# A change to a kernel

A Trainium2 kernel in raw Bass. Each change is traced through the code before it is run; then its result is given, and at the end why.

## The inputs

From the reference program:

~~~python
D_MODEL = 1024
BATCH = 1
SEQ = 512
DEPTH = 2
MIX_WIDTH = D_MODEL // 2
RET_HEADS = 4
RET_V_DIM = MIX_WIDTH // RET_HEADS
RET_QK_DIM = RET_V_DIM // 2
RET_CHUNK = 128
SC_WIDTH = MIX_WIDTH
SC_KERNEL = 3
CF_WIDTH = MIX_WIDTH
CF_KERNEL = 31
N_BRANCH = 3
D_FF = int(round(8 * D_MODEL / 3 / 256)) * 256
FFN_KERNEL = 3
ROPE_BASE = 10000.0
EPS = 1e-6
IN_SIZES = [RET_HEADS * RET_QK_DIM, RET_HEADS * RET_QK_DIM, MIX_WIDTH, MIX_WIDTH,
            SC_WIDTH, SC_WIDTH, SC_WIDTH, CF_WIDTH, CF_WIDTH, N_BRANCH * D_MODEL]
IN_WIDTH = sum(IN_SIZES)
CHUNK = 64
GM_WIDTH = 1024
GM_GROUPS = 4
GM_BLOCK = 128
MLA_HEADS = 8
MLA_NOPE = 128
MLA_ROPE = 64
MLA_VDIM = 128
MLA_QK_DIM = MLA_NOPE + MLA_ROPE
MLA_Q_RANK = 384
MLA_KV_RANK = 256
MLA_WIDTH = MLA_HEADS * MLA_VDIM
ROPE_THETA = 10000.0
Q_BLOCK = 128
LRU_WIDTH = 1280
LRU_BLOCKS = 16
LRU_BW = LRU_WIDTH // LRU_BLOCKS
LRU_C = 8.0
CONV_W = 4
N_IN = sum(IN_SIZES_2)
_drawn_inputs = setup_inputs
def setup_inputs(seed=0):
    out = dict(first_inputs(seed))
    for name, value in second_inputs(seed + 1).items():
        if name != "x":
            out[name + "_2"] = value
    return out
def setup_inputs(seed=0):
    import zlib
    import numpy as np
    out = dict(_drawn_inputs(seed))
    spreads = {}
    factors = {'cf_ln_b': 6.903,
     'pre_norm_g_2': 3.065,
     'gm_ln_g_2': 8.0,
     'gm_ln_b_2': 8.0,
     'gm_bs_2': 7.64,
     'mla_q_norm_g_2': 8.0,
     'mla_kv_norm_g_2': 8.0,
     'lru_conv_b_2': 22.772,
     'lru_b_a_2': 64.0,
     'lru_b_x_2': 64.0,
     'post_norm_g_2': 4.797}
    for name, (base, spread) in spreads.items():
        noise = np.random.default_rng([zlib.crc32(name.encode()), seed]).standard_normal(out[name].shape)
        drawn = base * np.exp(spread * noise) if base else spread * noise
        out[name] = __import__('jax').numpy.asarray(drawn.astype(out[name].dtype))
    for name, factor in factors.items():
        out[name] = (out[name] * factor).astype(out[name].dtype)
    return out
~~~

## The kernel

This version passes the check below. Parts that the changes do not touch are left out, as marked.

~~~python
from contextlib import ExitStack
import concourse.bass as bass
import numpy as np
from concourse import mybir
F32 = mybir.dt.float32
F32R = mybir.dt.float32r
ALU = mybir.AluOpType
ACT = mybir.ActivationFunctionType
AX_X = mybir.AxisListType.X
P = 128
S = 512
NT = S // P
# ... lines 13 to 67 left out
        A, L = "w_in_2", l + 2
# ... lines 69 to 124 left out
    at, out = 0, {}
# ... lines 126 to 162 left out
    def up(self, *events):
        self.n += self.step
        for e in events:
            Signal.value[e] = (self.sem, self.n)
        return self.sem, self.step
def at(*event):
    return Signal.value.get(event, (None, 0))
# ... lines 170 to 173 left out
    def wait_ge(self, sem, value):
        pass
class Waits:
    def __init__(self, e):
        self.e, self.past = e, {}
    def wait_ge(self, sem, value):
        assert sem is not None and value > 0, "a wait for what nothing signals"
        if self.past.get(id(sem), 0) < value:
            self.past[id(sem)] = value
            self.e.wait_ge(sem, value)
class Banks:
    def __init__(self):
        self.turn, self.held, self.tile, self.of = 0, set(), [None] * 8, {}
    def take(self, key, hold=False):
        while self.turn in self.held:
            self.turn = (self.turn + 1) % 8
        b = self.turn
        self.turn = (b + 1) % 8
        if hold:
            self.held.add(b)
        before, self.tile[b], self.of[key] = self.tile[b], key, b
        return b, before
    def let_go(self, key):
        self.held.discard(self.of[key])
    def take_from(self, key, old, hold=False):
# ... lines 199 to 201 left out
        before, self.tile[b], self.of[key] = self.tile[b], key, b
        return b, before
def put(table, first, items):
    for i, item in enumerate(items):
        table.setdefault(NAME[first] + i, []).extend(item)
# ... lines 207 to 226 left out
    return t
def beside():
    t = {}
# ... lines 230 to 236 stand in the diff
        put(t, f"{L}/ckv1", [[("n_squares", L, "q")], [("n_squares", L, "k")], [("n_root", L, "q")],
                             [("n_apply", L, "q"), ("n_root", L, "k")], [("n_apply", L, "k")]])
        put(t, f"{L}/prb_0", [[("layer_norm", L, i)] for i in range(4)])
# ... lines 240 to 243 left out
ROWS_T = {B: (24, (28, 29), (30, 31), 60) for B in (0, 1, 3)}
ROWS_T.update({B: (63, (60, 61), (67, 68), 62) for B in FFN})
ROWS_T.update({B: (32, (36, 37), (38, 39), 64) for B in (5, 6)})
# ... lines 247 to 252 left out
K_AT, QH_AT, QL_AT = (29, 30, 31, 68), (32, 33, 34, 35), (36, 37, 38, 39)
# ... lines 254 to 260 left out
def build(nc, x_in, wst, vec, cst, tab, gmb, gains_in, out):
    ctx = ExitStack()
    with ctx:
# ... lines 264 to 279 left out
        ident, ones = ct[:, 0, :], ct[:, 1, :]
# ... lines 281 to 287 left out
        def F(i, n=1):
            return view("f", F32, i * S, n * S)
        def R(i):
            return view("h", F32R, 0, 16 * S)[:, i * S:(i + 1) * S] if i < 16 else view("r", F32R, i * S, S)
# ... lines 292 to 298 left out
        def gain(B, norm, n):
            return F(ROWS_T[B][0], 4)[:, (2 * norm + n) * S:(2 * norm + n + 1) * S]
# ... lines 301 to 322 left out
        def vec1(L, name, n=0):
            return vt[:, L % 2, V1[name] + n:]
        def vec2(L, name, n=0):
# ... lines 326 to 328 left out
        group_done = Signal(sem("s_group_done"))
        hi_cut, lo_cut = (Signal(sem(n)) for n in ("s_hi_cut", "s_lo_cut"))
        act_tile, act_hi, act_square = (Signal(sem(n)) for n in ("s_act_tile", "s_act_hi", "s_act_square"))
        dve_tile, dve_lo, dve_tap, dve_col = (Signal(sem(n)) for n in ("s_dve_tile", "s_dve_lo", "s_dve_tap",
# ... lines 333 to 340 left out
        def landed(name):
            if name not in loads:
                loads[name] = sem(f"s_{name}")
            Signal.value[("landed", name)] = (loads[name], 16)
            return loads[name], 16
# ... lines 346 to 348 left out
        def bank(key):
            return ps[:, banks.of[key], :]
        def tensor(e, w):
            def take(key, hold=False):
                b, before = banks.take(key, hold)
                if before is not None:
                    w.wait_ge(*at("free", before))
                return ps[:, b, :]
            def take_from(key, old, hold=False):
                b, before = banks.take_from(key, old, hold)
                w.wait_ge(*at("free", before))
                return ps[:, b, :]
            def mm(o, a, b, start, stop):
                return e.matmul(o, a, b, start=start, stop=stop, skip_group_check=True)
# ... lines 363 to 375 left out
            def tile(name, xs, hold=False):
                slot(name)
                h, l = weights(name)
                o = take(name, hold)
                group(o, h, l, [k * P for k in range(len(xs))], xs).then_inc(
                    *group_done.up(("done", name), ("closed", NAME[name])))
            def slot(name):
                for step in BESIDE.get(NAME[name], ()):
                    small_step(*step)
            def columns(key, tiles, wait):
                o = take(key)
                w.wait_ge(*at("landed", "cst"))
# ... lines 388 to 391 left out
                last.then_inc(*group_done.up(("done", key)))
            def rows(key, r, c0, n, at_col, wait):
                o = take(key)
                w.wait_ge(*at("landed", "cst"))
# ... lines 396 to 399 left out
                last.then_inc(*group_done.up(("done", key)))
            def small_step(what, L=None, i=None, j=None):
                if what == "ret_turn":
                    o = take(("rt", L, i))
                    w.wait_ge(*at("landed", "cst"))
                    for n in range(NT):
                        w.wait_ge(*at("r_norm", L, i, n))
                        last = e.transpose(o[:, n * P:(n + 1) * P], F(40 + i)[:, n * P:(n + 1) * P], ident)
                    last.then_inc(*group_done.up(("done", ("rt", L, i))))
                elif what == "ln_centre":
                    o = take(("lnm", L))
                    w.wait_ge(*at("ln_sum", L))
                    mm(o, ones, F(62), True, True).then_inc(*group_done.up(("done", ("lnm", L))))
                elif what == "ln_root":
                    columns(("lcol", L), [F(62)], at("ln_added", L, 3))
                elif what == "ln_spread":
                    rows(("lrow", L), small(1), 0, NT, 0, at("root", "ln", L))
                elif what == "n_root":
                    columns(("ncol", L, i), [F(61 if i == "q" else 67)], at("n_added", L, i))
                elif what == "n_apply":
                    rows(("nrow", L, i), small(1 if i == "q" else 3), 0, NT, 0, at("root", "n" + i, L))
# ... lines 421 to 424 left out
            def early_first(B, n):
                name = EARLY[B][n]
                h, l = weights(name)
                o = take_from(name, ("tr", B, n // 2, n % 2), hold=True)
# ... lines 429 to 431 left out
            def early_second(B):
                for a in range(2):
                    for name in EARLY[B]:
# ... lines 435 to 438 left out
                                         k == 0, k == 7)
                        if a:
                            banks.let_go(name)
# ... lines 442 to 448 stand in the diff
                    w.wait_ge(*at("landed", "cst"))
                    w.wait_ge(*at("h_out", B, t, a))
                    for i in range(4):
                        last = e.transpose(o[:, i * P:(i + 1) * P], F(H[a])[:, i * P:(i + 1) * P], ident)
                    last.then_inc(*group_done.up(("done", key)))
            def rows_by(B, t, n, ks, xs, h, l, cols, last_k, closes=None):
                ts = slice(t * P, (t + 1) * P)
                for k, c in zip(ks, cols):
                    last = three(bank(("y", B, t, n)), xs[k][0][:, ts], xs[k][1][:, ts], h[:, c:c + S], l[:, c:c + S],
# ... lines 458 to 460 left out
                if ends:
                    last.then_inc(*group_done.up(*ends))
            def wo(B, xs, ts, c, n):
                name = f"{LAYER[B]}/wo{c}{n}"
                h, l = weights(name)
                for t in ts:
                    for k in (2 * c, 2 * c + 1):
                        w.wait_ge(*at("m_lo", LAYER[B], k))
                    rows_by(B, t, n, (2 * c, 2 * c + 1), xs, h, l, (0, S), 7, name if t == 3 else None)
            def dn(B, xs, ts, k):
# ... lines 471 to 516 left out
            def gate_proj(L, b, g, p, ys, ready, first=0, kind="one"):
                xs = pair(0, 8, 8)
                if first == 0:
                    tile(f"{L}/gate{g}_0", xs)
                for j in range(8):
# ... lines 522 to 526 left out
                    if kind == "pair":
# ... lines 528 to 536 left out
                        last.then_inc(*group_done.up(("done", key), *closes))
                    else:
                        n = 8 if len(ys) == 8 else 5
                        o = None
                        for k0 in range(0, len(ys), n):
# ... lines 542 to 549 left out
                            last.then_inc(*group_done.up(("closed", NAME[name]), *ends))
            def mixer1(L):
                xs = pair(0, 8, 8)
                for j in range(4):
                    for nm in ("ca", "cb"):
                        if f"{L}/{nm}{j}" not in EARLY[2 * L]:
                            tile(f"{L}/{nm}{j}", xs)
                for nm, j in (("q", 0), ("k", 0), ("q", 1), ("k", 1)):
                    tile(f"{L}/{nm}{j}", xs)
                o = [take(("v", L, t)) for t in range(NT)]
                for c in range(4):
                    slot(f"{L}/v{c}")
                    h, l = weights(f"{L}/v{c}")
                    for t in range(NT):
# ... lines 564 to 567 left out
                                         l[:, i * S:(i + 1) * S], k == 0, k == 7)
                        if c == 3:
                            closes = (("closed", NAME[f"{L}/v3"]),) if t == NT - 1 else ()
# ... lines 571 to 585 stand in the diff
                        w.wait_ge(*at("decayed", L, h, t))
                        for i in range(t + 1):
                            c = TRI[i] + (t - i) * P
                            last = mm(o[:, t * P:(t + 1) * P], scored(h % 2)[:, c:c + P], F(58 + i)[:, h * P:(h + 1) * P],
                                      i == 0, i == t)
# ... lines 591 to 599 stand in the diff
                boundary(2 * L + 1, pair(32, 40, 8))
            def ffn(L):
                xs = pair(0, 8, 8)
                for j in range(22):
                    for nm in ("upg", "upv"):
                        if f"{L}/{nm}{j}" not in EARLY[2 * L + 1]:
                            tile(f"{L}/{nm}{j}", xs)
                boundary(2 * L + 2, pair(16, 38, 22))
            def mixer2(L):
                xs = pair(0, 8, 8)
                tile(f"{L}/ckv1", xs)
                tile(f"{L}/kr", xs)
                tile(f"{L}/zb0", xs)
                tile(f"{L}/zb1", xs)
                qs, ks = pair(32, 35, 3), pair(38, 40, 2)
                for p in range(2):
                    slot(f"{L}/qr{p}")
                    h, l = weights(f"{L}/qr{p}")
                    for j in range(2):
                        o = take(("qr", L, 2 * p + j))
# ... lines 620 to 623 left out
                        last.then_inc(*group_done.up(("done", ("qr", L, 2 * p + j)), *closes))
                for n in range(2):
                    h, l = weights(f"{L}/vb{n}")
                    for t in range(NT):
# ... lines 628 to 634 left out
                        last.then_inc(*group_done.up(("done", ("vb", L, n, t)), *closes))
                def heads(h):
                    hi, lo = weights(f"{L}/qk{h}")
                    o = take(("qn", L, h))
                    group(o, hi, lo, [k * P for k in range(3)], qs).then_inc(*group_done.up(("done", ("qn", L, h))))
# ... lines 640 to 646 left out
                def scores(h):
# ... lines 648 to 652 left out
                    for i in range(NT):
# ... lines 654 to 658 left out
                        mm(o[:, 0:n], qr[:, b], kr_l[:, 0:n], False, True).then_inc(
                            *group_done.up(("done", ("s", L, h, i))))
                def turn(h):
                    for a, ms in enumerate(((0,), (1,), (2, 3))):
# ... lines 663 to 669 left out
                        last.then_inc(*group_done.up(("done", ("pt", L, h, a))))
                def values(h):
# ... lines 672 to 678 left out
                    last.then_inc(*group_done.up(("done", ("ob", L, h))))
                def last_gate(some):
# ... lines 681 to 685 left out
                    if some[-1] == 7:
                        last.then_inc(*group_done.up(("done", name), ("closed", NAME[name])))
# ... lines 688 to 700 left out
                for n in range(2):
                    o = [take(("va", L, n, t)) for t in range(NT)]
                    for c in range(4):
                        name = f"{L}/va{n}_{c}"
                        h, l = weights(name)
                        for t in range(NT):
# ... lines 707 to 712 left out
                            if c == 3:
                                last.then_inc(*group_done.up(("done", ("va", L, n, t)), *closes))
                            elif closes:
                                last.then_inc(*group_done.up(*closes))
# ... lines 717 to 719 left out
                for j in range(8):
# ... lines 721 to 725 left out
                    for b in range(NT):
                        w.wait_ge(*at("ln", L, b))
                        last = mm(o[:, b * P:(b + 1) * P], F(32 + 2 * b, 2)[:, j * P:(j + 1) * P],
                                  F(44)[:, (j // 2) * P:(j // 2 + 1) * P], True, True)
                    last.then_inc(*group_done.up(("done", ("mix", L, j))))
                gate_proj(L, "a", "a", "a", pair(16, 24, 8), ("a_lo", L))
                for hf in range(2):
                    for j in range(5 * hf, 5 * hf + 5):
                        tile(f"{L}/xc{j}", xs)
                    for j in range(5 * hf, 5 * hf + 5):
# ... lines 736 to 740 left out
                        o = take(("ra", L, j))
                        group(o, h, l, [k * P for k in range(len(ks))], xc).then_inc(
                            *group_done.up(("done", ("ra", L, j))))
                        o = take(("ri", L, j))
                        group(o, h, l, [(len(ks) + k) * P for k in range(len(ks))], xc).then_inc(
                            *group_done.up(("done", ("ri", L, j)), ("closed", NAME[f"{L}/lru{j}"])))
# ... lines 747 to 757 stand in the diff
            for L in (0, 1):
                mixer1(L)
                ffn(L)
            for L in (2, 3):
                mixer2(L)
        def scalar(e, w):
            cut_at = [0]
            def cut(upto):
                while cut_at[0] <= min(upto, len(CHUNKS) - 1):
# ... lines 767 to 771 left out
                    elif RING[c] >= NSP:
# ... lines 773 to 775 left out
            def slot(name):
                cut(NAME[name] + LA)
                for step in BESIDE.get(NAME[name], ()):
                    small_step(*step)
            def small_step(what, L=None, i=None, j=None):
                if what == "tap" and i == 30:
                    w.wait_ge(*at("glu", L, j))
                    w.wait_ge(*at("landed", f"vec{L}"))
                    e.activation(F(20 + j), F(16 + j), ACT.Identity, bias=vec1(L, "cfb", j)[:, 0:1],
                                 scale=vec1(L, "cfw", 31 * j + 30)[:, 0:1]).then_inc(*act_tile.up(("tap", L, 30, j)))
                elif what == "ret_norm":
                    rs = small(2 + i % 2)
                    w.wait_ge(*at("r_shift", L, i))
                    for n in range(NT):
                        ts = slice(n * P, (n + 1) * P)
                        e.activation(F(40 + i)[:, ts], bank(("o", L, i))[:, ts], ACT.Identity, bias=rs[:, 4 + n:5 + n],
                                     scale=rs[:, n:n + 1]).then_inc(*act_tile.up(("r_norm", L, i, n), ("free", ("o", L, i))))
                elif what == "ret_out":
                    hi_part(F(64 + i % 2), R(40 + i), at("r_out", L, i), ("ret_hi", L, i))
                elif what == "ln_centre":
                    for j in range(4):
                        w.wait_ge(*at("ln_centred", L, j))
                        if j == 0:
                            w.wait_ge(*at("done", ("lnm", L)))
                        e.activation(F(62 + j), F(20 + j), ACT.Square).then_inc(*act_square.up(("ln_square", L, j)))
                elif what == "ln_out":
                    w.wait_ge(*at("ln_scaled", L, i))
                    if i > 1:
                        w.wait_ge(*at("cf_lo", L, i - 2))
                    q = F(63 + i % 2)
                    e.activation(q, F(20 + i), ACT.Sigmoid, bias=vec1(L, "lnb", i)[:, 0:1]).then_inc(
                        *act_tile.up(("ln_gate", L, i)))
                    hi_part(q, R(24 + i), at("ln_silu", L, i), ("cf_hi", L, i))
                elif what == "n_squares":
                    tiles, acc, tmp = ((47, 48, 49), 61, (62, 63)) if i == "q" else ((50, 51), 67, (68,))
                    for n, f in enumerate(tiles):
                        w.wait_ge(*at("copied", L, f))
                        if n == 0:
                            e.activation(F(acc), F(f), ACT.Square).then_inc(*act_square.up(("n_square", L, i, 0)))
                        else:
                            e.activation(F(tmp[n - 1]), F(f), ACT.Square).then_inc(
                                *act_square.up(("n_square", L, i, n)))
                elif what == "n_apply":
                    n, hi, tmp = (3, 32, (64, 65, 66)) if i == "q" else (2, 38, (55, 56))
                    for k in range(n):
                        hi_part(F(tmp[k]), R(hi + k), at("n_scaled", L, i, k), ("n_hi", L, i, k))
            last_squares = []
            def squares(B, t, kind):
                for n in range(2):
                    key = ("y", B, t, n)
                    if kind == "y":
                        w.wait_ge(*at("done", key))
                    else:
                        w.wait_ge(*(at("x_new", B, t, n) if B else at("landed", f"x{t}")))
                    m = n + (0 if kind == "y" else 4)
                    if last_squares:
                        w.wait_ge(*at(*last_squares[0]))
                    last_squares[:] = [("squares", kind, B, t, n)]
                    e.activation(F(ROWS_T[B][3]), bank(key) if kind == "y" else xt(t, n), ACT.Square, scale=1.0 / 32,
                                 accum_out=stat(t)[:, m:m + 1]).then_inc(*act_square.up(("squares", kind, B, t, n)))
            def h_hi(B, t):
                for a in range(2):
                    w.wait_ge(*at("done", ("tr", B, t, a)))
                    e.copy(parts(0, t, a), turned(("tr", B, t, a))).then_inc(*act_hi.up(("h_hi", B, t, a)))
# ... lines 840 to 843 left out
            def copied(key, dst, event, *more):
                w.wait_ge(*at("done", key))
                for x in more:
                    w.wait_ge(*x)
                e.copy(dst, bank(key)).then_inc(*act_tile.up(event, ("free", key)))
# ... lines 849 to 915 left out
            def mixer1(L):
                for j in range(4):
# ... lines 918 to 923 left out
                    e.activation(F(62 + j % 2), bank(key), ACT.Sigmoid).then_inc(
                        *act_tile.up(("glu_gate", L, j), ("free", key)))
                for r, (nm, j) in enumerate((("q", 0), ("k", 0), ("q", 1), ("k", 1))):
                    slot(f"{L}/{nm}{j}")
                    copied(f"{L}/{nm}{j}", F(ROPE_T[0][r]), ("to_rotate", L, r))
                def query_key(p):
                    hi_part(F(SWAP_T[0][2 * p]), R(ROPE_T[0][2 * p]), at("roped", L, 2 * p), ("q_hi", L, p))
                    w.wait_ge(*at("roped", L, 2 * p + 1))
                    for m in range(2):
                        part = slice(64 * m, 64 * m + 64)
                        e.copy(R(K_AT[2 * p + m])[part, :], F(SWAP_T[0][2 * p + 1])[part, :]).then_inc(
                            *act_hi.up(("k_hi", L, 2 * p + m)))
                for c in range(4):
                    slot(f"{L}/v{c}")
                    if c == 2:
                        query_key(0)
                for t in range(NT):
                    copied(("v", L, t), F(58 + t), ("v", L, t))
                for h in range(4):
# ... lines 943 to 955 stand in the diff
                    slot(f"{L}/sc{j}")
                    if j:
                        w.wait_ge(*at("sc_tap", L, j - 1, 2))
                    copied(f"{L}/sc{j}", F(66), ("sc", L, j))
# ... lines 960 to 991 left out
            def mixer2(L):
                u = small(0)[:, 0:10]
                w.wait_ge(*at("landed", f"vec{L}"))
# ... lines 995 to 1148 left out
                        e.activation(r, r, ACT.Sqrt, scale=-1.0, bias=1.0).then_inc(*act_tile.up(("mult", L, j)))
# ... lines 1150 to 1162 left out
                    for x in last:
                        c_part(x)
                def cut_merged(j):
# ... lines 1166 to 1177 stand in the diff
            squares(0, 2, "x")
            cut(1)
            squares(0, 3, "x")
# ... lines 1181 to 1189 left out
        def vector(e, w):
# ... lines 1191 to 1199 left out
            def slot(name):
                cut(NAME[name] + LA)
                for step in BESIDE.get(NAME[name], ()):
                    small_step(*step)
# ... lines 1204 to 1206 left out
            def col(key, n, D, q, event):
                w.wait_ge(*at("done", key))
                e.tensor_scalar(q[:, 0:n], bank(key)[:, 0:n], 1.0 / D, EPS, ALU.mult, ALU.add).then_inc(
                    *dve_col.up(event, ("free", key)))
            def small_step(what, L=None, i=None, j=None):
                if what == "tap" and i < 30:
                    s = 30 - i
                    w.wait_ge(*at("tap", L, i + 1, j))
# ... lines 1215 to 1221 stand in the diff
                        e.bn_stats(st[:, 6 * n:6 * n + 6], bank(("o", L, i))[:, n * P:(n + 1) * P]).then_inc(
                            *dve_col.up(("r_stats", L, i, n)))
                    for n in range(NT):
# ... lines 1225 to 1233 left out
                elif what == "ret_out":
                    key, q = ("rt", L, i), F(64 + i % 2)
                    w.wait_ge(*at("done", key))
                    e.tensor_tensor(q, F(44 + i), bank(key), ALU.mult).then_inc(
                        *dve_tile.up(("r_out", L, i), ("free", key)))
                    lo_part(q, R(40 + i), R(44 + i), at("ret_hi", L, i), ("ret_lo", L, i))
                elif what == "ln_centre":
# ... lines 1241 to 1248 left out
                elif what == "ln_out":
# ... lines 1250 to 1252 left out
                    e.scalar_tensor_tensor(out=C, in0=C, scalar=vec1(L, "lng", i)[:, 0:1], in1=bank(key), op0=ALU.mult,
                                           op1=ALU.mult).then_inc(*dve_tile.up(("ln_scaled", L, i), ("free", key)))
                    w.wait_ge(*at("ln_gate", L, i))
                    e.scalar_tensor_tensor(out=q, in0=C, scalar=vec1(L, "lnb", i)[:, 0:1], in1=q, op0=ALU.add,
                                           op1=ALU.mult).then_inc(*dve_tile.up(("ln_silu", L, i)))
# ... lines 1258 to 1260 left out
                elif what == "n_apply":
                    key = ("nrow", L, i)
                    n, src, hi, lo, tmp, gain = (3, 47, 32, 35, (64, 65, 66), "qg") if i == "q" else \
# ... lines 1264 to 1271 left out
                elif what == "layer_norm":
# ... lines 1273 to 1282 left out
                    w.wait_ge(*at("landed", f"ln{L - 2}0"))
                    e.scalar_tensor_tensor(out=vv, in0=vv, scalar=mv[:, 0:1], in1=F(40, 2), op0=ALU.subtract,
                                           op1=ALU.mult).then_inc(*dve_tile.up(("va_gain", L, i)))
                    w.wait_ge(*at("root", "va", L, i))
                    w.wait_ge(*at("va_gain", L, i))
                    w.wait_ge(*at("landed", f"ln{L - 2}1"))
                    e.scalar_tensor_tensor(out=vv, in0=vv, scalar=mv[:, 3:4], in1=F(42, 2), op0=ALU.mult,
                                           op1=ALU.add).then_inc(*dve_tile.up(("ln", L, i)))
            def mean(B, t, kind):
                m = 0 if kind == "y" else 4
                w.wait_ge(*at("squares", kind, B, t, 1))
                e.tensor_scalar(stat(t)[:, m + 2:m + 3], stat(t)[:, m:m + 1], stat(t)[:, m + 1:m + 2], EPS, ALU.add,
                                ALU.add).then_inc(*dve_col.up(("mean", kind, B, t)))
            def y_mean(B, t):
                T = ROWS_T[B][1]
                w.wait_ge(*at("landed", f"gain{B}"))
                for n in range(2):
                    key = ("y", B, t, n)
                    w.wait_ge(*at("squares", "y", B, t, n))
                    if n:
                        mean(B, t, "y")
                    if t:
                        w.wait_ge(*at("x_new", B, t - 1, n))
                    e.tensor_tensor(F(T[n]), gain(B, 0, n), bank(key), ALU.mult).then_inc(
                        *dve_tile.up(("y_gained", B, t, n), ("free", key)))
            def renew(B, t):
                T = ROWS_T[B][1]
                w.wait_ge(*at("root", "y", B, t))
                for n in range(2):
                    w.wait_ge(*at("y_gained", B, t, n))
# ... lines 1313 to 1323 stand in the diff
            def h_lo(B, t):
                for a in range(2):
                    key = ("tr", B, t, a)
                    w.wait_ge(*at("h_hi", B, t, a))
                    e.tensor_tensor(parts(1, t, a), turned(key), parts(0, t, a).bitcast(F32), ALU.subtract).then_inc(
                        *dve_lo.up(("h_lo", B, t, a), ("free", key)))
# ... lines 1330 to 1412 left out
                        *dve_tile.up(("free", key), *events))
# ... lines 1414 to 1417 left out
            def swapped(L, r, sin):
                q = F(SWAP_T[L // 2][r])
                w.wait_ge(*at("swap", L, r))
                w.wait_ge(*at("landed", f"sin{L}"))
                e.tensor_tensor(q, q, F(sin), ALU.mult).then_inc(*dve_tile.up(("sin", L, r)))
            def mixer1(L):
                for j in range(4):
# ... lines 1425 to 1428 left out
                    e.tensor_tensor(F(16 + j), F(62 + j % 2), bank(key), ALU.mult).then_inc(
                        *dve_tile.up(("glu", L, j), ("free", key)))
                for nm, j in (("q", 0), ("k", 0), ("q", 1), ("k", 1)):
                    slot(f"{L}/{nm}{j}")
                def query_key(p):
                    q = SWAP_T[0][2 * p]
                    lo_part(F(q), R(ROPE_T[0][2 * p]), R(q), at("q_hi", L, p), ("q_lo", L, p))
                    for m in range(2):
                        part, other = slice(64 * m, 64 * m + 64), slice(64 - 64 * m, 128 - 64 * m)
                        k = R(K_AT[2 * p + m])
                        lo_part(F(SWAP_T[0][2 * p + 1])[part, :], k[part, :], k[other, :], at("k_hi", L, 2 * p + m),
                                ("k_lo", L, 2 * p + m))
                for c in range(4):
                    swapped(L, c, 53)
# ... lines 1443 to 1458 stand in the diff
                    for i in range(NT):
                        n, key = S - P * i, ("qk", L, h, i)
# ... lines 1461 to 1468 stand in the diff
                    q, u = F(66), F(67 + j % 2)
                    w.wait_ge(*at("sc", L, j))
                    w.wait_ge(*at("done", f"{L}/sx{j}"))
                    e.tensor_tensor(q, q, bank(f"{L}/sx{j}"), ALU.mult).then_inc(
                        *dve_tile.up(("scx", L, j), ("free", f"{L}/sx{j}")))
# ... lines 1474 to 1481 left out
                    e.tensor_tensor(u, u, bank(f"{L}/sb{j}"), ALU.mult).then_inc(
                        *dve_tile.up(("scb", L, j), ("free", f"{L}/sb{j}")))
# ... lines 1484 to 1490 left out
            def ffn(L):
                for j in range(22):
# ... lines 1493 to 1506 left out
                    e.tensor_tensor(q, q, F(61 + 3 * (j % 3)), ALU.mult).then_inc(*dve_tile.up(("f_out", L, j)))
                    lo_part(q, R(16 + j), R(38 + j), at("f_hi", L, j), ("f_lo", L, j))
                boundary(2 * L + 2)
            def mixer2(L):
# ... lines 1511 to 1585 left out
                def scores(h):
                    mx, rs = small(2 * (h % 2)), small(2 * (h % 2) + 1)
                    for i in range(NT):
# ... lines 1589 to 1591 left out
                        e.memset(o[0:64, i * P + 64:(i + 1) * P], -1e30).then_inc(*dve_tile.up(("s_mask", L, h, i)))
# ... lines 1593 to 1599 left out
                    e.reciprocal(rs[:, 4:8], rs[:, 0:4]).then_inc(*dve_tile.up(("s_recip", L, h)))
# ... lines 1601 to 1632 left out
                w.wait_ge(*at("landed", f"ws{L - 2}0"))
# ... lines 1634 to 1641 left out
                for j in range(8):
# ... lines 1643 to 1648 left out
                    w.wait_ge(*at("landed", f"ws{L - 2}1"))
# ... lines 1650 to 1662 left out
                for hf in range(2):
# ... lines 1664 to 1675 left out
                    def gates(t):
# ... lines 1677 to 1681 left out
                        e.tensor_scalar(r, r, 1.0, None, ALU.min).then_inc(*dve_tile.up(("a2_min", L, j)))
                        e.scalar_tensor_tensor(out=q, in0=q, scalar=1.0, in1=F(16 + t), op0=ALU.add,
                                               op1=ALU.mult).then_inc(*dve_tile.up(("ix", L, j)))
# ... lines 1685 to 1690 left out
                    def scan(t):
# ... lines 1692 to 1695 left out
                        e.scalar_tensor_tensor(out=r, in0=r, scalar=0.5, in1=q, op0=ALU.mult, op1=ALU.mult).then_inc(
                            *dve_tile.up(("bterm", L, j)))
                        w.wait_ge(*at("bterm", L, j))
                        e.tensor_tensor_scan(q, a_, r, 0.0, ALU.mult, ALU.add).then_inc(*dve_tile.up(("c_scan", L, j)))
                        w.wait_ge(*at("c_scan", L, j))
                        e.scalar_tensor_tensor(out=q, in0=q, scalar=0.5, in1=z, op0=ALU.mult, op1=ALU.mult).then_inc(
                            *dve_tile.up(("c_out", L, j)))
# ... lines 1703 to 1715 left out
                    for x in last:
                        c_part(x)
                def cut_merged(j):
# ... lines 1719 to 1725 stand in the diff
            mean(0, 1, "x")
            h_out(0, 1)
            cut(0)
# ... lines 1729 to 1744 left out
        def gpsimd(e, w):
            def root(src, dst, n, wait, event):
                w.wait_ge(*at("half"))
# ... lines 1748 to 1754 stand in the diff
                    root(mv[:, 8:12], rs, NT, at("col", "ret", L, i), ("root", "ret", L, i))
                    w.wait_ge(*at("root", "ret", L, i))
                    w.wait_ge(*at("r_mean", L, i))
                    e.tensor_tensor(rs[:, 4:8], mv[:, 12:16], rs[:, 0:4], ALU.mult).then_inc(
                        *pool_col.up(("r_shift", L, i)))
                elif what == "ln_sum":
                    acc = F(62)
                    for j in range(4):
                        w.wait_ge(*at("tap", L, 0, j))
                    w.wait_ge(*at("ret_lo", L, 3))
                    e.tensor_tensor(acc, F(20), F(21), ALU.add).then_inc(*pool_sum.up(("ln_sum2", L)))
                    w.wait_ge(*at("ln_sum2", L))
                    e.tensor_tensor(acc, acc, F(22), ALU.add).then_inc(*pool_sum.up(("ln_sum3", L)))
                    w.wait_ge(*at("ln_sum3", L))
                    e.tensor_tensor(acc, acc, F(23), ALU.add).then_inc(*pool_sum.up(("ln_sum", L)))
                elif what == "ln_centre":
                    for j in (1, 2, 3):
                        w.wait_ge(*at("ln_square", L, j))
                        if j > 1:
                            w.wait_ge(*at("ln_added", L, j - 1))
                        e.tensor_tensor(F(62), F(62), F(62 + j), ALU.add).then_inc(*pool_sum.up(("ln_added", L, j)))
                elif what == "ln_root":
                    root(small(0), small(1), NT, at("col", "ln", L), ("root", "ln", L))
                elif what == "n_squares":
                    acc, tmp = (61, (62, 63)) if i == "q" else (67, (68,))
                    for n, t in enumerate(tmp):
                        w.wait_ge(*at("n_square", L, i, n + 1))
                        if n:
                            w.wait_ge(*at("n_part", L, i))
                        e.tensor_tensor(F(acc), F(acc), F(t), ALU.add).then_inc(
                            *pool_sum.up(("n_added", L, i) if t == tmp[-1] else ("n_part", L, i)))
                elif what == "n_root":
                    src, dst = (0, 1) if i == "q" else (2, 3)
                    root(small(src), small(dst), NT, at("col", "n" + i, L), ("root", "n" + i, L))
                elif what == "layer_norm":
                    mv = small(6 + i % 2)
                    w.wait_ge(*at("col", "va", L, i))
                    e.tensor_tensor(mv[:, 3:4], mv[:, 2:3], half[:, 0:1], ALU.pow).then_inc(
                        *pool_col.up(("root", "va", L, i)))
# ... lines 1794 to 1797 left out
            def roped(L, r, cos):
                t, q = F(ROPE_T[L // 2][r]), F(SWAP_T[L // 2][r])
                w.wait_ge(*at("landed", f"cos{L}"))
# ... lines 1801 to 1805 left out
            def gains(B):
                w.wait_ge(*at("f_lo", LAYER[B], NF - 1) if B in FFN else at("done", ("pr", LAYER[B], 2 if B < 5 else "c", 7)))
                e.dma_start(F(ROWS_T[B][0], 4), gains_in[B]).then_inc(*landed(f"gain{B}"))
# ... lines 1809 to 1828 left out
            def mixer1(L):
                if L:
                    w.wait_ge(*at("done", ("y", 2, 3, 1)))
                for i in range(2):
                    e.dma_start(F(52 + i), tab[:, i * S:(i + 1) * S]).then_inc(*landed(f"{('cos', 'sin')[i]}{L}"))
                for h in range(4):
                    e.dma_start(F(54 + h), tab[:, (2 + h) * S:(3 + h) * S]).then_inc(*landed(f"dec{L}{h}"))
                e.dma_start(vt[:, 1 - L, :], vec[L + 1]).then_inc(*landed(f"vec{L + 1}"))
# ... lines 1837 to 1843 stand in the diff
                add_gated(L, 2)
                boundary(2 * L + 1)
            def ffn(L):
                for j in range(22):
                    t = 60 + 3 * (j % 3)
                    w.wait_ge(*at("f_tap", L, j, 0, 2))
                    w.wait_ge(*at("f_tap", L, j, 1, 2))
                    e.tensor_tensor(F(t + 1), F(t), F(t + 1), ALU.mult).then_inc(*pool_tile.up(("f_prod", L, j)))
                boundary(2 * L + 2)
            def mixer2(L):
                w.wait_ge(*at("done", ("y", L + 2, 3, 1)))
                w.wait_ge(*at("x_new", L + 2, 3, 1))
                for i in range(2):
                    e.dma_start(F(59 + i), tab[:, i * S:(i + 1) * S]).then_inc(*landed(f"{('cos', 'sin')[i]}{L}"))
                if L == 2:
                    e.dma_start(vt[:, 1, :], vec[3]).then_inc(*landed("vec3"))
                small_step("n_squares", L, "q")
                small_step("n_squares", L, "k")
                small_step("n_root", L, "q")
                small_step("n_root", L, "k")
# ... lines 1864 to 1866 left out
                for i in range(2):
                    e.dma_start(F(40 + 2 * i, 2), gmb[L - 2, :, 2 * i * S:(2 * i + 2) * S]).then_inc(
                        *landed(f"ln{L - 2}{i}"))
                for i in range(2):
                    e.dma_start(F(44 + i), gmb[L - 2, :, (4 + i) * S:(5 + i) * S]).then_inc(*landed(f"ws{L - 2}{i}"))
                for i in range(4):
                    small_step("layer_norm", L, i)
# ... lines 1874 to 1885 left out
            for L in (2, 3):
                mixer2(L)
        def sync(e, w):
# ... lines 1889 to 1896 stand in the diff
                for i in range(4):
                    e.dma_start(q[32 * i:32 * i + 32, :], t[32 * (i ^ 1):32 * (i ^ 1) + 32, :]).then_inc(
                        *swap_done[r].up(*((("swap", L, r),) if i == 3 else ())))
            def spread(L, r):
                w.wait_ge(*at("q_lo", L, r // 2))
                for src, dst in ((ROPE_T[0][r], QH_AT), (SWAP_T[0][r], QL_AT)):
                    for m in range(2):
                        for n in range(2):
                            last = ((dst, m, n) == (QL_AT, 1, 1))
                            e.dma_start(R(dst[r + m])[64 * n:64 * n + 64, :].bitcast(F32), R(src)[64 * m:64 * m + 64, :].bitcast(F32)).then_inc(
                                *spread_done[r].up(*((("spread", L, r),) if last else ())))
            for c in range(len(CHUNKS)):
# ... lines 1909 to 1912 left out
                if c in SPREAD_AT:
                    spread(*SPREAD_AT[c])
                e.dma_start(raw[:, c % NRAW, 0:WIDTH[c]], wst[c, :, 0:WIDTH[c]]).then_inc(s_raw[c % NRAW], 16)
                if c == 1:
                    rows_in(2)
                    rows_in(3)
                if c == NRAW - 1:
                    e.dma_start(vt[:, 0, :], vec[0]).then_inc(*landed("vec0"))
            for t in range(NT):
                for n in range(2):
                    w.wait_ge(*at("x_new", 6, t, n))
# ... lines 1924 to 1931 left out
        for program, engine in programs:
# ... lines 1933 to 1982 left out
    after = [None] + [a[n][l] for l in range(2) for n in ("norm_mix_post", "norm_ffn_post")] + list(a["post_norm_g_2"])
    before = [a[n][l] for l in range(2) for n in ("norm_mix_pre", "norm_ffn_pre")] + list(a["pre_norm_g_2"]) + [None]
    for B in range(7):
# ... lines 1986 to 2003 left out
def kernel(**inputs):
# ... lines 2005 to 2007 left out
    cst, tab = constants()
# ... lines 2009 to 2024 left out
~~~

## The check

Each version is built for the chip and then run in the instruction-level simulator with its race detector on. The run must end, and the outputs must be finite and agree with the reference within bounds. A version can fail by a data race, a semaphore race, a deadlock, NaN or inf, wrong values, a read of memory that it has not written, or a refusal by the build. The simulator fills memory that was never written with NaN and refuses most reads of bytes that still belong to an earlier tile. The race detector takes semaphore waits and drains, with what follows from them, as order. Queue order serves between TensorE's matmuls and transposes, except in the row-tile case below; on another engine it does not order a compute instruction's write after an earlier compute instruction's read, whatever the distance. It also counts as data races, when nothing orders them, two engines on one PSUM bank and 32-partition quadrant, reads included; two matmuls from different row tiles of one tiling mode into one bank and quadrant; and two Pool instructions in which different Q7 cores both read or both write the same 16 partitions, the cores being counted from each operand's start partition. A wait on an engine's compute instruction covers its earlier compute instructions. Most reads of SBUF or PSUM bytes last written under another tensor's name are refused, padding included.

## Change 1, to the kernel above

~~~diff
--- before.py
+++ after.py
@@ -230,7 +230,8 @@
     for L in (0, 1):
         for chunk, taps in tap_plan(L).items():
             t.setdefault(chunk, []).extend(("tap", L, i, j) for i, j in taps)
-        put(t, f"{L}/sc0", [[("ret_norm", L, 3), ("ret_out", L, 2)], [], [("ret_turn", L, 3)], [("ret_out", L, 3)]])
+        put(t, f"{L}/sc0", [[("ret_norm", L, 2)], [("ret_stats", L, 3), ("ret_out", L, 2)], [("ret_norm", L, 3)],
+                            [("ret_turn", L, 3)], [("ret_out", L, 3)]])
         put(t, f"{L}/gate0_7", [[("ln_sum", L)], [], [("ln_centre", L)], [], [], [("ln_root", L)], [("ln_spread", L)]]
             + [[("ln_out", L, j)] for j in range(4)])
     for L in (2, 3):
@@ -442,7 +443,7 @@
                             last.then_inc(*group_done.up(("done", name), ("closed", NAME[name])))
                 banks.turn = banks.of["tr", B, 2, 0]
             def turn_rows(B, t):
-                H = ROWS_T[B][2]
+                H = ROWS_T[B][2 if t < 3 else 1]
                 for a in range(2):
                     key = ("tr", B, t, a)
                     o = take_from(key, ("y", B, t, a)) if B else take(key)
@@ -571,15 +572,7 @@
                             last.then_inc(*group_done.up(("done", ("v", L, t)), *closes))
                         elif t == NT - 1:
                             last.then_inc(*group_done.up(("closed", NAME[f"{L}/v{c}"])))
-                for h in range(4):
-                    tile(f"{L}/g{h}", xs)
-                    w.wait_ge(*at("k_lo", L, h))
-                    w.wait_ge(*at("spread", L, 2 * (h // 2)))
-                    for i in range(NT):
-                        o, key = take(("qk", L, h, i)), R(K_AT[h])[:, i * P:(i + 1) * P]
-                        mm(o[:, 0:S - P * i], key, R(QH_AT[h])[:, i * P:S], True, False)
-                        mm(o[:, 0:S - P * i], key, R(QL_AT[h])[:, i * P:S], False, True).then_inc(
-                            *group_done.up(("done", ("qk", L, h, i))))
+                def retained(h):
                     o = take(("o", L, h))
                     for t in range(NT):
                         w.wait_ge(*at("v", L, t))
@@ -591,9 +584,22 @@
                     last.then_inc(*group_done.up(("done", ("o", L, h))))
                     if h:
                         small_step("ret_turn", L, h - 1)
+                for h in range(4):
+                    tile(f"{L}/g{h}", xs)
+                    if h:
+                        retained(h - 1)
+                    w.wait_ge(*at("k_lo", L, h))
+                    w.wait_ge(*at("spread", L, 2 * (h // 2)))
+                    for i in range(NT):
+                        o, key = take(("qk", L, h, i)), R(K_AT[h])[:, i * P:(i + 1) * P]
+                        mm(o[:, 0:S - P * i], key, R(QH_AT[h])[:, i * P:S], True, False)
+                        mm(o[:, 0:S - P * i], key, R(QL_AT[h])[:, i * P:S], False, True).then_inc(
+                            *group_done.up(("done", ("qk", L, h, i))))
                 for j in range(4):
                     for nm in ("sc", "sx", "sb"):
                         tile(f"{L}/{nm}{j}", xs)
+                        if (nm, j) == ("sc", 0):
+                            retained(3)
                 gate_proj(L, 0, "0", "0", pair(40, 44, 4), ("ret_lo", L), kind="pair")
                 gate_proj(L, 1, "1", "1", pair(32, 36, 4), ("sc_lo", L), kind="pair")
                 gate_proj(L, 2, "2", "2", pair(24, 28, 4), ("cf_lo", L), kind="pair")
@@ -747,11 +753,6 @@
                         tile(f"{L}/zc{j}", xs)
                 gate_proj(L, "c", "c", "c", pair(32, 42, 10), ("c_lo", L))
                 boundary(L + 3, pair(16, 24, 8))
-            w.wait_ge(*at("landed", "cst"))
-            w.wait_ge(*at("landed", "gain0"))
-            for n in range(2):
-                o = take(("gain", n))
-                mm(o, ones, F(ROWS_T[0][0], 2)[:, n * S:(n + 1) * S], True, True).then_inc(*group_done.up(("done", ("gain", n))))
             turn_rows(0, 0)
             turn_rows(0, 1)
             after(0, ("e0", "e1", "t2", "t3", "e2", "e3"))
@@ -943,13 +944,13 @@
                     slot(f"{L}/g{h}")
                     if h == 0:
                         query_key(1)
+                    if h > 1:
+                        small_step("ret_norm", L, h - 2)
                     key = f"{L}/g{h}"
                     w.wait_ge(*at("done", key))
                     if h > 1:
                         w.wait_ge(*at("g_silu", L, h - 2))
                     e.activation(F(62 + h % 2), bank(key), ACT.Sigmoid).then_inc(*act_tile.up(("g_gate", L, h)))
-                    if h:
-                        small_step("ret_norm", L, h - 1)
                     if h > 1:
                         small_step("ret_out", L, h - 2)
                 for j in range(4):
@@ -1166,12 +1167,9 @@
                     hi_part(F(56 + j), R(16 + j), at("merged", L, j), ("m_hi", L, j), at("done", ("ri", L, 9)))
                 gate_proj(L, "c", "c", "c", cut_merged=cut_merged)
                 boundary(L + 3)
-            w.wait_ge(*at("gain0_empty"))
-            e.dma_start(F(ROWS_T[0][0], 2)[0:1, :], gains_in[0, 0:1, 2 * S:4 * S]).then_inc(*landed("gain0"))
-            squares(0, 0, "x")
-            for n in range(2):
-                copied(("gain", n), gain(0, 1, n), ("gain0", n))
-            squares(0, 1, "x")
+            e.dma_start(F(ROWS_T[0][0], 4)[:, 2 * S:4 * S], gains_in[0, :, 2 * S:4 * S]).then_inc(*landed("gain0"))
+            for t in range(2):
+                squares(0, t, "x")
             cut(0)
             h_hi(0, 0)
             h_hi(0, 1)
@@ -1215,7 +1213,7 @@
                     C = F(20 + j)[:, s:S]
                     e.scalar_tensor_tensor(out=C, in0=F(16 + j)[:, 0:S - s], scalar=vec1(L, "cfw", 31 * j + i)[:, 0:1],
                                            in1=C, op0=ALU.mult, op1=ALU.add).then_inc(*dve_tap.up(("tap", L, i, j)))
-                elif what == "ret_norm":
+                elif what == "ret_stats":
                     st, mv = sm2[:, i % 2, 0:24], sm2[:, i % 2, 24:40]
                     w.wait_ge(*at("done", ("o", L, i)))
                     for n in range(NT):
@@ -1313,11 +1311,11 @@
                     e.scalar_tensor_tensor(out=xt(t, n), in0=F(T[n]), scalar=stat(t)[:, 3:4], in1=xt(t, n), op0=ALU.mult,
                                            op1=ALU.add).then_inc(*dve_tile.up(("x_new", B, t, n)))
             def h_out(B, t):
-                H = ROWS_T[B][2]
+                H = ROWS_T[B][2 if t < 3 else 1]
                 w.wait_ge(*at("root", "x", B, t))
-                w.wait_ge(*(at("landed", f"gain{B}") if B else at("gain0", 1)))
+                w.wait_ge(*at("landed", f"gain{B}"))
                 for n in range(2):
-                    if t:
+                    if t in (1, 2):
                         w.wait_ge(*at("done", ("tr", B, t - 1, n)))
                     e.scalar_tensor_tensor(out=F(H[n]), in0=xt(t, n), scalar=stat(t)[:, 7:8], in1=gain(B, 1, n), op0=ALU.mult,
                                            op1=ALU.mult).then_inc(*dve_tile.up(("h_out", B, t, n)))
@@ -1443,16 +1441,7 @@
                     slot(f"{L}/v{c}")
                     if c == 2:
                         query_key(0)
-                for h in range(4):
-                    key = f"{L}/g{h}"
-                    slot(key)
-                    if h == 0:
-                        query_key(1)
-                    if h:
-                        small_step("ret_norm", L, h - 1)
-                    w.wait_ge(*at("g_gate", L, h))
-                    e.tensor_tensor(F(44 + h), F(62 + h % 2), bank(key), ALU.mult).then_inc(
-                        *dve_tile.up(("g_silu", L, h), ("free", key)))
+                def decayed(h):
                     w.wait_ge(*at("landed", f"dec{L}{h}"))
                     if h > 1:
                         w.wait_ge(*at("done", ("o", L, h - 2)))
@@ -1461,8 +1450,21 @@
                         w.wait_ge(*at("done", key))
                         e.tensor_tensor(scored(h % 2)[:, TRI[i]:TRI[i] + n], bank(key)[:, 0:n], F(54 + h)[:, 0:n],
                                         ALU.mult).then_inc(*dve_tile.up(("decayed", L, h, i), ("free", key)))
+                for h in range(4):
+                    key = f"{L}/g{h}"
+                    if h:
+                        decayed(h - 1)
+                    slot(key)
+                    if h == 0:
+                        query_key(1)
+                    w.wait_ge(*at("g_gate", L, h))
+                    e.tensor_tensor(F(44 + h), F(62 + h % 2), bank(key), ALU.mult).then_inc(
+                        *dve_tile.up(("g_silu", L, h), ("free", key)))
+                    if h:
+                        small_step("ret_stats", L, h - 1)
                     if h > 1:
                         small_step("ret_out", L, h - 2)
+                decayed(3)
                 for j in range(4):
                     slot(f"{L}/sc{j}")
                     slot(f"{L}/sx{j}")
@@ -1719,7 +1721,6 @@
                     lo_part(F(56 + j), R(16 + j), R(24 + j), at("m_hi", L, j), ("m_lo", L, j))
                 gate_proj(L, "c", "c", "c", cut_merged=cut_merged)
                 boundary(L + 3)
-            e.memset(F(ROWS_T[0][0], 2), 0.0).then_inc(*dve_tile.up(("gain0_empty",)))
             e.memset(half, -0.5).then_inc(*dve_col.up(("half",)))
             mean(0, 0, "x")
             h_out(0, 0)
@@ -1748,7 +1749,7 @@
                 w.wait_ge(*wait)
                 e.tensor_tensor(dst[:, 0:n], src[:, 0:n], half[:, 0:n], ALU.pow).then_inc(*pool_col.up(event))
             def small_step(what, L=None, i=None, j=None):
-                if what == "ret_norm":
+                if what == "ret_stats":
                     mv, rs = sm2[:, i % 2, 24:40], small(2 + i % 2)
                     if i > 1:
                         w.wait_ge(*at("r_norm", L, i - 2, 3))
@@ -1837,7 +1838,7 @@
                 for r in range(4):
                     roped(L, r, 52)
                 for h in range(4):
-                    small_step("ret_norm", L, h)
+                    small_step("ret_stats", L, h)
                 for step in BESIDE_LN:
                     small_step(step, L)
                 add_gated(L, 1)
@@ -1889,8 +1890,8 @@
             def rows_in(i):
                 e.dma_start(X[:, 2 * i * S:(2 * i + 2) * S], x_in[:, 2 * i * S:(2 * i + 2) * S]).then_inc(*landed(f"x{i}"))
             rows_in(0)
+            rows_in(1)
             e.dma_start(ct[:, :, :].rearrange("p a b -> p (a b)"), cst).then_inc(*landed("cst"))
-            rows_in(1)
             def swap(L, r):
                 t, q = F(ROPE_T[L // 2][r]), F(SWAP_T[L // 2][r])
                 w.wait_ge(*at("to_rotate", L, r))
~~~

### Trace

1. Hunks in order.
   - BESIDE at `sc0`: the `ret_norm`, `ret_stats`, `ret_out` and `ret_turn` steps for heads 2 and 3 move over slots sc0 onwards.
   - `turn_rows`: H for t = 3 becomes `ROWS_T[B][1]`, an SBUF index.
   - Tensor `mixer1`: the o-product becomes `retained(h)`, one head late; bank order changes.
   - Tensor start: the `("gain", n)` matmuls go, so the first banks shift.
   - Scalar `mixer1`: `ret_norm` runs for h-2, before the wait on g.
   - Scalar start: a full 128-partition DMA into F(26), F(27).
   - Vector: the `ret_norm` branch is renamed `ret_stats`.
   - `h_out`: the same H choice, a `landed gain` wait for every B, and a `tr` wait only for t in (1, 2).
   - Vector `mixer1`: `decayed(h)` is split off.
   - Vector start: the memset goes.
   - Pool: branch and call are renamed.
   - Sync: x1 is loaded before cst.

2. The gain load. Now `F(ROWS_T[0][0], 4)[:, 2 * S:4 * S]` is columns of tiles 26 and 27, and `gain(0, 1, n)` reads `(2 + n) * S` of the same view. The boundary form `e.dma_start(F(ROWS_T[B][0], 4), gains_in[B])` shows that gains_in carries all 128 partitions. `h_out` waits `landed gain0`. The readers of `gain0_empty`, `("gain0", n)` and `("done", ("gain", n))` are removed with their writers. That `gains_in[0]` is filled on every row is in lines left out.

3. Starting banks. `take` gives tr(0,0) banks 0 and 1, tr(0,1) banks 2 and 3. Then e0 and e1 take 0 and 1 with hold, t2 gets 4 and 5, t3 gets 6 and 7, and e2, e3 take 2 and 3. The turn is reset to bank 4. Each `take_from` waits `free` of the tr key, set by `h_lo`. No clash is seen.

4. Retention order: can it deadlock? PE at h = 2: tile g2, then `retained(1)`, which waits `decayed(1, *)` and then `ret_turn(0)`.
   - Vector runs `decayed(1)` before slot g2, needing qk(1), already issued on PE.
   - `ret_turn(0)` waits `r_norm(0, n)`; ACT issues it at g2 before its wait on g2, after `r_shift(0)`.
   - `r_shift(0)` needs the stats of head 0, done by Vector at h = 1, after g_silu(1).
   - Last trip: `retained(3)` follows tile sc0; `decayed(3)` stands before Vector's sc loop. `ret_stats 3` is one slot after sc0, so o(3) is already issued on PE. `ret_norm 2` is at slot sc0 on ACT, which `ret_turn(2)` needs.

   No cycle shows.

5. Banks in that loop: g0, qk0 x4, g1, o0, qk1 x4, g2, o1, rt0, qk2 x4. Counting from g0 as position 1, o0 is position 7; position 15 is the first qk2, which waits `free` of o0, set by r_norm(0). ACT reaches that without needing qk2. rt0 at position 14 replaces g1, freed by g_silu(1). This closes at those `before` waits.

6. H at t = 3 on Vector: `renew` reads F(T[n]) and `h_out(B, 3)` then writes F(T[n]); is that write ordered after the read? `h_out` waits `root x`, which comes from `mean` of x, which waits `squares x`, and ACT's squares wait `x_new(B, 3, n)` for n = 0 and 1. The chain covers both reads. `y_mean` writes T only before that. Within Vector this holds. For B = 0, tiles 28 and 29 have no earlier user shown, and the x squares write tile 60.

7. Who else takes T once `renew` is done? Index sets: B in (0, 1, 3) has T = (28, 29), B in FFN has (60, 61), and B in (5, 6) has (36, 37). With `range(7)`, FFN holds 2 and 4.
   - After B = 0: K_AT[0] = 29 is written by ACT `e.copy(R(K_AT...))`, later than ACT's own wait `done ("tr", B, t, a)` in `h_hi`, which covers the transpose.
   - After B = 2, `mixer1(1)`: ACT copies v into F(58 + t), 58 to 61, also after h_hi(2, 3). Pool's early loads there go to 52 to 57, off T.

8. After B = 4 comes `mixer2(2)`. The Pool lines are:
   `w.wait_ge(*at("done", ("y", L + 2, 3, 1)))`, `w.wait_ge(*at("x_new", L + 2, 3, 1))`, then `e.dma_start(F(59 + i), tab[:, i * S:(i + 1) * S])` for i = 0, 1.
   With L = 2 the waits are on y(4,3,1) and x_new(4,3,1), and the destinations are F(59) and F(60).
   F(60) is T[0] for B = 4. Formerly its last use was Vector's read for x_new(4,3,0), before x_new(4,3,1), so the wait sufficed. H was then (67, 68), not touched by this DMA.

9. Now `h_out(4, 3)` writes `F(H[0])` = F(60), and `turn_rows(4, 3)` reads F(60) in four transposes with `w.wait_ge(*at("h_out", B, t, a))`. Both come after x_new(4,3,1): h_out waits `root x (4, 3)`, behind mean, squares and x_new.
   Does something else hold the DMA back? The two printed waits are satisfied at x_new(4,3,1). Even if Pool itself issues root x(4,3) in its boundary before mixer2, that instruction precedes h_out rather than following it, so the DMA may start while Vector writes F(60) or before PE reads it. Pool's boundary body is in lines left out; its known duty feeds h_out, and a wait there on the transposes has no printed line.
   So the sin-table DMA write to tile 60 is unordered against Vector's write of h and against PE's reads. If the DMA lands between them, the transposed h is the sin table. If it lands first, h overwrites sin. Same bytes, two writers, no semaphore.

10. Remaining: L = 3 has B = 5 with T = (36, 37), and its tables go to 59 and 60, so no overlap. B = 6 ends the kernel. The sync reorder only shifts loads, each with its own `landed` semaphore.

11. Weighing: start-up, banks and retention order close on printed waits. The reuse of tile 60 at B = 4, t = 3 against Pool's sin load does not. The detector goes by semaphore order, so the forecast is a data race between the table DMA and h_out or the transposes; wrong values would be only its consequence. What could overturn it is an unseen Pool wait in its boundary.

Verdict before the run: it fails with a data race (chance of passing: 8 in 100).

### Result

The version failed with a data race.

~~~text
RaceCondition: Single-core race (core 0)
WRITE(f30720_512_61) without proper synchronization with prior op WRITE(f30720_512_61) which is DVE instruction #1314, but this WRITE is only synchronized with DVE instructions through #1312. The current op is SDMA packets on SWDGE queue 0 (qPoolDynamic) engines 0,1,2,3,4,5,6,7,8,9,10,11,12,13,14,15 (#19 on engine 0).
Prior Instruction I-23542 : DVE TensorScalarPtr wait:S[s_pool_col]>=54 out=[dt.float32@f30720_512_61_set:[[512, 128], [1, 512]]] in=[dt.float32@X_set+3072:[[4096, 128], [1, 512]], dt.float32@sm_set+119:[[160, 128], [1, 1]], dt.float32@f32256_2048_167_set+1024:[[2048, 128], [1, 512]]] op0=AluOpType.mult reverse0=False op1=AluOpType.mult reverse1=False apply_transpose=False is_tensor_scalar_addr=False is_scalar_tensor_tensor=True is_tensor_tensor_scan=False negate_second_output=False  update:S[s_dve_tile]++1
Current Instruction I-26283 :  PL DMACopy out=[dt.float32@f30720_512_61_set:[[512, 128], [1, 512]]] in=[dt.float32@tab_set+512:[[3072, 128], [1, 512]]] queue=qPoolDynamic mode=Copy oob_is_err=True cce_op=AluOpType.bypass single_packet=False ant_dge_precooked=False  update:S[s_sin2]+=16
~~~

## Trying a fix

Steps 8 and 9 found it. `f30720_512_61` is F(60), since 30720 = 60 * 512. The prior write, DVE #1314, is `h_out(4, 3)` with n = 0; the current op is the `sin2` load on Pool, covered only through #1312. It must also follow the transposes of F(60).

~~~diff
--- before.py
+++ after.py
@@ -1855,4 +1855,5 @@
                 w.wait_ge(*at("done", ("y", L + 2, 3, 1)))
                 w.wait_ge(*at("x_new", L + 2, 3, 1))
+                w.wait_ge(*at("done", ("tr", L + 2, 3, 0)))
                 for i in range(2):
                     e.dma_start(F(59 + i), tab[:, i * S:(i + 1) * S]).then_inc(*landed(f"{('cos', 'sin')[i]}{L}"))
~~~

The transposes of `("tr", 4, 3, 0)` waited for `h_out`, so their increment orders both the write and the reads of F(60) before the load. F(61) has no Pool load. The transposes need root x(4, 3), which Pool likely issues in its boundary before `mixer2`, so no cycle is expected; L = 3 gains one harmless wait. The run had already passed blocks 0 to 3. What remains is a hidden fault in layers 2 and 3. Chance of passing: 88 in 100.

The patched version passed the check.

The run confirms that ordering the table loads behind `("tr", 4, 3, 0)` closes the race and that no cycle arises; the patched version was not run on a chip. The patch cures the fault and keeps the whole change. It orders more than the race needs: the loads of F(59) and `vec3` wait too, as do the table loads of L = 3, where the rows use (36, 37). A wait before the i = 1 load, for L = 2 alone, would be narrower.

## Why change 1 failed

A load into a tile must be ordered after the tile's last write and last read. A wait on another engine covers only what precedes the event it names, and `h_out` follows `x_new`. Before the change the rows of B = 4 stood in (67, 68) at t = 3 too, so the read in `renew` was the last use of F(60).

A chip is exposed as well: the Trainium skill, in "Trainium Architecture — The Big Picture", states that the engines run in parallel and synchronize only through semaphores, and no printed wait of the failing version covers `h_out`. The sin table could be overwritten by h, or h by it.

The trace in hindsight. The forecast was right. Steps 7 to 9 decided it: the indices of T for `FFN`, the DMA into F(60), and `x_new` preceding `h_out`.

Step 5's count holds: o0 is position 7, rt0 is 14, the first qk2 is 15, eight after o0.

Steps 2 and 9 rest partly on left-out lines: the rows of `gains_in[0]`, and Pool's boundary. The failing run settles the second, since no hidden wait orders the DMA after `h_out`. The patched version, which adds one line, passed with the start-up loads, banks and retention order of steps 2 to 5 as the change left them, so under this check they hold together; none was tested alone.

To carry over. When a change moves a buffer's use to another tile, look for every later writer of that tile and check that its wait covers the new last use; here the DMA still waited only for the old last reader.
